# A change to a kernel

A Trainium2 kernel in Tile. Each change is traced through the code before it is run; then its result is given, and at the end why.

## The inputs

From the reference program:

~~~python
D_MODEL = 1024
BATCH = 1
SEQ = 1024
DEPTH = 1
MEM_LEN = 256
N_HEADS_MLA = 8
QK_NOPE_DIM = 64
QK_ROPE_DIM = 32
QK_HEAD_DIM = QK_NOPE_DIM + QK_ROPE_DIM
V_HEAD_DIM = 64
Q_LORA_RANK = 3 * D_MODEL // 8
KV_LORA_RANK = D_MODEL // 4
MLA_WIDTH = N_HEADS_MLA * V_HEAD_DIM
CONV_WIDTH = D_MODEL // 2
CONV_K = 3
N_HEADS_MEM = 4
MEM_HEAD_DIM = 128
MEM_WIDTH = N_HEADS_MEM * MEM_HEAD_DIM
N_BRANCH = 3
ROPE_BASE = 10000.0
Q_BLOCK = 128
EPS = 1e-6
IN_SIZES = (Q_LORA_RANK, KV_LORA_RANK, QK_ROPE_DIM,
            CONV_WIDTH, CONV_WIDTH, CONV_WIDTH,
            MEM_WIDTH,
            MLA_WIDTH, CONV_WIDTH, MEM_WIDTH,
            N_BRANCH * D_MODEL)
IN_WIDTH = sum(IN_SIZES)
kernel_name = 'hybrid_mla_shortconv_memxattn_encoder'
_drawn_inputs = setup_inputs
def setup_inputs(seed: int = 0) -> dict:
    key = jax.random.key(seed)
    ks = jax.random.split(key, 24)
    def nrm(k, shape, scale):
        return jax.random.normal(k, shape, jnp.float32) * scale
    def gain(k, shape):
        return 1.0 + 0.1 * jax.random.normal(k, shape, jnp.float32)
    x = nrm(ks[0], (BATCH, SEQ, D_MODEL), 1.0)
    mem = nrm(ks[1], (BATCH, MEM_LEN, D_MODEL), 1.0)
    offset = jax.random.randint(ks[2], (BATCH, 1), 0, 1024, dtype=jnp.int32)
    positions = jnp.arange(SEQ, dtype=jnp.int32)[None, :] + offset
    return {
        'x': x,
        'mem': mem,
        'positions': positions,
        'norm_g': gain(ks[3], (DEPTH, D_MODEL)),
        'w_in': nrm(ks[4], (DEPTH, D_MODEL, IN_WIDTH), D_MODEL ** -0.5),
        'b_gate': nrm(ks[5], (DEPTH, N_BRANCH * D_MODEL), 0.1),
        'q_norm_g': gain(ks[6], (DEPTH, Q_LORA_RANK)),
        'w_uq': nrm(ks[7], (DEPTH, Q_LORA_RANK, N_HEADS_MLA * QK_HEAD_DIM), Q_LORA_RANK ** -0.5),
        'kv_norm_g': gain(ks[8], (DEPTH, KV_LORA_RANK)),
        'w_ukv': nrm(ks[9], (DEPTH, KV_LORA_RANK, N_HEADS_MLA * (QK_NOPE_DIM + V_HEAD_DIM)), KV_LORA_RANK ** -0.5),
        'q_head_g': gain(ks[10], (DEPTH, QK_HEAD_DIM)),
        'k_head_g': gain(ks[11], (DEPTH, QK_HEAD_DIM)),
        'conv_w': nrm(ks[12], (DEPTH, CONV_K, CONV_WIDTH), CONV_K ** -0.5),
        'conv_b': nrm(ks[13], (DEPTH, CONV_WIDTH), 0.1),
        'mem_norm_g': gain(ks[14], (DEPTH, D_MODEL)),
        'w_mkv': nrm(ks[15], (DEPTH, D_MODEL, 2 * MEM_WIDTH), D_MODEL ** -0.5),
        'mem_q_g': gain(ks[16], (DEPTH, MEM_HEAD_DIM)),
        'mem_k_g': gain(ks[17], (DEPTH, MEM_HEAD_DIM)),
        'w_br_attn': nrm(ks[18], (DEPTH, MLA_WIDTH, D_MODEL), MLA_WIDTH ** -0.5),
        'w_br_conv': nrm(ks[19], (DEPTH, CONV_WIDTH, D_MODEL), CONV_WIDTH ** -0.5),
        'w_br_mem': nrm(ks[20], (DEPTH, MEM_WIDTH, D_MODEL), MEM_WIDTH ** -0.5),
        'w_out': nrm(ks[21], (DEPTH, D_MODEL, D_MODEL), D_MODEL ** -0.5),
    }
def setup_inputs(seed=0):
    import zlib
    import numpy as np
    out = dict(_drawn_inputs(seed))
    spreads = {}
    factors = {'b_gate': 4.716,
     'q_norm_g': 8.0,
     'kv_norm_g': 8.0,
     'q_head_g': 8.0,
     'k_head_g': 8.0,
     'mem_norm_g': 8.0,
     'mem_q_g': 8.0,
     'mem_k_g': 8.0,
     'conv_b': 6.672}
    for name, (base, spread) in spreads.items():
        noise = np.random.default_rng([zlib.crc32(name.encode()), seed]).standard_normal(out[name].shape)
        drawn = base * np.exp(spread * noise) if base else spread * noise
        out[name] = __import__('jax').numpy.asarray(drawn.astype(out[name].dtype))
    for name, factor in factors.items():
        out[name] = (out[name] * factor).astype(out[name].dtype)
    return out
~~~

## The kernel

This version passes the check below. Parts that the changes do not touch are left out, as marked.

~~~python
from contextlib import ExitStack
import numpy as np
import concourse.bass as bass
import concourse.tile as tile
from concourse import mybir
from concourse.masks import make_identity
F32 = mybir.dt.float32
F32R = mybir.dt.float32r
I32 = mybir.dt.int32
U16 = mybir.dt.uint16
AF = mybir.ActivationFunctionType
ALU = mybir.AluOpType
AX = mybir.AxisListType
PSUM = bass.MemoryType.PSUM
P = 128
LATE = (0, 1.5, 1.2)
RB = (1,30,46)
BP, BT, BW, BPP = 1,1,1,2
LQ, LT, LO = 1,1,0
MT = (16,16,16)
MP = (8,8,8)
LO_N = (3,1)
XB = 4
WE = "PPVPVPVP"
PD = [(0,0,0,0,0)]+[(0,0,0,0,0)]*2+[(9,9,9,9,9)]*5
PULLS = [0] * 8 + [60]
S = 1024
D = 1024
TB = S // P
KT = D // P
M = 256
H = 8
DN, DR, DH, DV = 64, 32, 96, 64
QL, KL = 384, 256
HM, DM = 4, 128
EPS = 1e-6
MAGIC = 12582912.0
NB = 256
def _turn_parts():
    from fractions import Fraction
    two_pi = Fraction("6.28318530717958647692528676655900576839433879875021164194988918461563281257241799725606965068")
    rest = 1 / two_pi
    parts = []
    for i in range(5):
        unit = Fraction(1, 2 ** (14 + 12 * i))
        q = rest / unit
        n = q.numerator // q.denominator
        parts.append(float(n * unit))
        rest -= n * unit
    return parts
def _halves(t, x):
    t = t.bitcast(U16)
    if len(t.shape) == 2:
        return t.rearrange("p (c h) -> p h c", h=2)[:, x]
    return t.rearrange("p a (c h) -> p h a c", h=2)[:, x]
def step(gen, n=10 ** 9):
    for _, _ in zip(range(n), gen):
        pass
class K:
    def __init__(self, tc, a):
        self.tc = tc
        self.nc = tc.nc
        self.a = a
    def split(self, raw, hi, lo, eng="P", eng_lo=None):
        nc = self.nc
        eng_lo = eng_lo or eng
        if eng == "P":
            nc.gpsimd.tensor_scalar(out=hi, in0=raw, scalar1=1.0, scalar2=1.0, op0=ALU.mult, op1=ALU.mult)
        elif eng == "A":
            nc.scalar.copy(hi, raw)
        else:
            nc.vector.tensor_copy(hi, raw)
        e = nc.gpsimd if eng_lo == "P" else nc.vector
        e.tensor_tensor(out=lo, in0=raw, in1=hi.bitcast(F32), op=ALU.subtract)
    def planes(self, src, pl, plt):
        n = pl.shape[-1]
        for x in range(2):
            self.nc.vector.tensor_copy(pl[:, x], _halves(src, x))
            self.turned = self.nc.sync.dma_start_transpose(plt[:, x], pl[:, x]).ins
    def words(self, out, plt):
        for x in range(2):
            self.nc.scalar.copy(_halves(out, x), plt[:, x])
    def evac(self, ps, hi, lo, scale=None):
        nc = self.nc
        if scale is None:
            nc.scalar.copy(hi, ps)
            nc.vector.tensor_tensor(out=lo, in0=ps, in1=hi.bitcast(F32), op=ALU.subtract)
        else:
            nc.scalar.activation(out=hi, in_=ps, func=AF.Copy, scale=scale)
            nc.vector.scalar_tensor_tensor(out=lo, in0=ps, scalar=scale, in1=hi.bitcast(F32), op0=ALU.mult, op1=ALU.subtract)
    def rstd(self, out, ssq, n):
        nc = self.nc
        k = ssq.shape[-1]
        nc.vector.tensor_scalar(out=out, in0=ssq, scalar1=1.0 / n, scalar2=EPS, op0=ALU.mult, op1=ALU.add)
        nc.gpsimd.tensor_tensor(out=out, in0=out, in1=self.nhalf[:, :k], op=ALU.pow)
    def mm3(self, out, lh, ll, rh, rl, f, e):
        mm = self.nc.tensor.matmul
        mm(out, lh, rh, start=f, stop=False)
        mm(out, lh, rl, start=False, stop=False)
        mm(out, ll, rh, start=False, stop=e)
    def pool(self, st, name, bufs=1, side="left", **k):
        return st.enter_context(self.tc.tile_pool(name=name, bufs=bufs, side=side, reuse_waits="tile", **k))
    def psum(self, st, name):
        return st.enter_context(self.tc.tile_pool(name=name, bufs=1, space=PSUM, reuse_waits="tile"))
    def run(self):
        tc, nc, a = self.tc, self.nc, self.a
        with ExitStack() as st:
            const = self.pool(st, "const")
            dram = st.enter_context(tc.tile_pool(name="dram", bufs=1, space=bass.MemoryType.DRAM))
            self.const = const
            self.ident = const.tile([P, P], F32, name="ident")
            make_identity(nc, self.ident)
            self.nhalf = const.tile([P, 8], F32, name="nhalf")
            nc.gpsimd.memset(self.nhalf, -0.5)
            nc.scalar.activation(out=const.tile([P, 8], F32, name="warm"), in_=self.nhalf, func=AF.Sin)
            sm = self.small = const.tile([P, 132], F32, name="small")
            self.gc, self.bg = sm[:, 0:8], sm[:, 8:32]
            self.cw = sm[:, 32:48].rearrange("p (c k) -> p c k", k=4)
            self.mg, self.hg = sm[:, 48:50], sm[:DH, 50:52]
            d = self.d = {}
            d["r"] = dram.tile([8, P, 3, S], F32, name="d_r")
            for n in ("ga", "gm"):
                d[n] = dram.tile([P, 4, S], F32, name="d_" + n)
            for n in ("oc", "om", "oa"):
                for x in "hl":
                    d[n + x] = dram.tile([P, 4, S], F32, name="d_%s%s" % (n, x))
            for n in "qk":
                d[n] = dram.tile([H, DH, 2, S], F32, name="d_" + n)
            d["v"] = dram.tile([P, TB, H, 2 * DV], F32, name="d_v")
            self.st = st
            self.s_o = st.enter_context(ExitStack())
            with ExitStack() as s2:
                sh = st.enter_context(ExitStack())
                hp = self.pool(sh, "hT")
                self.hh = hp.tile([P, KT, S], F32R, name="hh")
                self.hl = hp.tile([P, KT, S], F32R, name="hl")
# ... lines 137 to 139 left out
    def rope_tables(self, pool, pos, big, big2):
        nc, a, v = self.nc, self.a, self.nc.vector
        sh = [P, TB, 16]
        self.tabs = pool.tile([P, 2, 2, TB, 2, 16], F32, name="tabs")
        inv = self.small[:, 52:68]
        gr = self.small[:, 68:132].rearrange("p (i d) -> p i d", d=DR)
        gs = pool.tile([P, 2, DR], F32, name="gs")
        v.tensor_scalar_mul(gs[:, :, :16], gr[:, :, 16:], -1.0)
        v.tensor_copy(gs[:, :, 16:], gr[:, :, :16])
        posf = pool.tile([P, TB], F32, name="posf")
# ... lines 150 to 166 left out
        for i, part in enumerate(reversed(_turn_parts())):
# ... lines 168 to 170 left out
            yield
            v.scalar_tensor_tensor(out=f_ if i == 0 else n_, in0=h_, scalar=part, in1=n_, op0=ALU.mult, op1=ALU.subtract)
            yield
            if i:
# ... lines 175 to 195 left out
        sn, cs = hi, lo
        nc.scalar.activation(out=sn, in_=t, func=AF.Sin)
        nc.scalar.activation(out=cs, in_=n, func=AF.Sin)
        for i in range(2):
            for j, (tr, g) in enumerate(((cs, gr), (sn, gs))):
                v.tensor_tensor(out=self.tabs[:, i, j], in0=tr.unsqueeze(2).broadcast_to([P, TB, 2, 16]),
                                in1=g[:, i].rearrange("p (a b) -> p a b", a=2).unsqueeze(1).broadcast_to([P, TB, 2, 16]), op=ALU.mult)
                yield
    def phase1(self, sr):
        tc, nc, a, d = self.tc, self.nc, self.a, self.d
        v, gp = nc.vector, nc.gpsimd
        with ExitStack() as st:
            wk = self.pool(st, "wk0")
            sl = st.enter_context(ExitStack())
            wlp = self.pool(sl, "wlat", side="right")
            xp = self.pool(sl, "xp", side="right")
            s_ps = sl.enter_context(ExitStack())
            ps = self.psum(s_ps, "ps0")
            man = sl.enter_context(ExitStack())
            man.enter_context(tc.manual_schedule(engines={mybir.EngineType.PE}))
            gl = wlp.tile([P, QL + KL], F32, name="gl")
            wh = wlp.tile([P, KT, 672], F32R, name="wh")
            wl = wlp.tile([P, KT, 672], F32R, name="wl")
            X, HN, LT, KN, QN = {}, {}, {}, {}, {}
            def load_x1(tb):
                X[tb] = xp.tile([P, D], F32, name="raw", bufs=XB),
                nc.sync.dma_start(X[tb][0], a["x"][tb * P:(tb + 1) * P, :])
            def load_x2(tb):
                X[tb] += xp.tile([P, KT, P], F32, name="raw", bufs=XB),
                nc.sync.dma_start(X[tb][1], a["xt"][tb])
            def load_x(tb):
                load_x1(tb)
                load_x2(tb)
            def stA1(tb):
                x = X[tb][0]
                st1 = wk.tile([P, 2], F32, name="st1", bufs=3)
                nc.scalar.activation(out=x, in_=x, func=AF.Square, accum_out=st1[:, 0:1])
                self.rstd(st1[:, 1:2], st1[:, 0:1], D)
                rb = ps.tile([P, 4, P], F32, name="tr", bufs=2)[:, 0, :]
                nc.tensor.transpose(rb, st1[:, 1:2].broadcast_to([P, P]), self.ident)
                X[tb] += rb,
            def stA(tb, n=2):
                ts = slice(tb * P, (tb + 1) * P)
                if len(X[tb]) == 2:
                    stA1(tb)
                _, xt, rb = X.pop(tb)
                for g in range(n):
                    ks = range(g * KT // n, (g + 1) * KT // n)
                    c = slice(ks[0], ks[-1] + 1)
                    for kt in ks:
                        v.scalar_tensor_tensor(out=xt[:, kt, :], in0=xt[:, kt, :], scalar=self.gc[:, kt:kt + 1], in1=rb, op0=ALU.mult, op1=ALU.mult)
                    self.split(xt[:, c], self.hh[:, c, ts], self.hl[:, c, ts], "A", "V")
            def stB(*tbs, rb={}):
                acc = {}
                for tb in tbs:
                    t = [ps.tile([P, 512], F32, name=n, bufs=3) for n in ("pq", "pk")]
                    acc[tb] = t[0][:, :QL], t[1][:, :KL + DR]
                seq = [(kt + LATE[i] + 1.6 * (tb != tbs[0]), kt, i, tb) for kt in range(KT) for i in range(3) for tb in tbs]
                seq = [x[1:] for x in (sorted(seq) if len(tbs) > 1 else seq)]
                n = {tb: 0 for tb in tbs}
                for i, (kt, t, tb) in enumerate(seq):
                    if i in rb:
                        rb[i]()
                    ts = slice(tb * P, (tb + 1) * P)
                    lhs = (self.hl if t == 2 else self.hh)[:, kt, ts]
                    w = (wl if t == 1 else wh)[:, kt]
                    n[tb] += 1
                    for o, c in zip(acc[tb], (slice(0, QL), slice(QL, 672))):
                        nc.tensor.matmul(o, lhs, w[:, c], start=n[tb] == 1, stop=n[tb] == 3 * KT)
                for tb in tbs:
                    finB(tb, *acc[tb])
            def finB(tb, pq, pk):
                kro = wk.tile([P, 4, DR], F32, name="kro", bufs=TB)
                kp = kro[:, 0, :]
                nc.scalar.copy(kp, pk[:, KL:])
                s = wk.tile([P, 5], F32, name="st2", bufs=TB)
                ls = wk.tile([P, QL + KL], F32, name="ls", bufs=TB - 1)
                nc.scalar.activation(out=ls[:, :QL], in_=pq, func=AF.Square, scale=QL ** -0.5, accum_out=s[:, 0:1])
                nc.scalar.activation(out=ls[:, QL:], in_=pk[:, :KL], func=AF.Square, scale=KL ** -0.5, accum_out=s[:, 1:2])
                nc.scalar.activation(out=kro[:, 1, :], in_=kp, func=AF.Square, accum_out=s[:, 4:5])
                self.rstd(s[:, 2:4], s[:, 0:2], 1.0)
                v.scalar_tensor_tensor(out=ls[:, :QL], in0=pq, scalar=s[:, 2:3], in1=gl[:, :QL], op0=ALU.mult, op1=ALU.mult)
                v.scalar_tensor_tensor(out=ls[:, QL:], in0=pk[:, :KL], scalar=s[:, 3:4], in1=gl[:, QL:], op0=ALU.mult, op1=ALU.mult)
                HN[tb] = (ls, kro, s[:, 4:5])
            def stC(tb):
                ls = HN[tb][0]
                hi = wk.tile([P, 5, P], F32R, name="lath", bufs=2)
                lo = wk.tile([P, 5, P], F32R, name="latl", bufs=2)
                for c0, n in ((0, 3), (3, 2)):
                    tr = ps.tile([P, 4, P], F32, name="tr", bufs=2)
                    for j in range(n):
                        nc.tensor.transpose(tr[:, j, :], ls[:, (c0 + j) * P:(c0 + j + 1) * P], self.ident)
                    self.evac(tr[:, :n, :], hi[:, c0:c0 + n, :], lo[:, c0:c0 + n, :])
                LT[tb] = (hi, lo)
            def stD(tb):
                hi, lo = LT.pop(tb)
                _, kro, spe = HN.pop(tb)
                kp = kro[:, 0, :]
                tabs = self.tabs
# ... lines 295 to 298 left out
                pv = ps.tile([P, 4, 2, DV], F32, name="mm", bufs=3)
                for k in range(2):
                    self.mm3(pv, hi[:, 3 + k, :], lo[:, 3 + k, :], wkh[:, k, 512:], wkl[:, k, 512:], k == 0, k == 1)
                vst = wd.tile([P, 4, 4, DV], F32R, name="vst")
# ... lines 303 to 305 left out
                pk = ps.tile([P, H, DN], F32, name="mm", bufs=3)
                for k in range(2):
                    self.mm3(pk, hi[:, 3 + k, :], lo[:, 3 + k, :], wkh[:, k, :512], wkl[:, k, :512], k == 0, k == 1)
                kn = KN[tb] = wd.tile([P, H, DH], F32, name="kn")
                sq = wd.tile([P, H, DN], F32, name="sq")
                nc.scalar.activation(out=sq, in_=pk, func=AF.Square)
                s = wd.tile([P, 2 * H], F32, name="kst", bufs=2)
                v.tensor_reduce(out=s[:, :H], in_=sq, axis=AX.X, op=ALU.add)
                v.tensor_scalar_add(s[:, :H], s[:, :H], spe)
                self.rstd(s[:, H:], s[:, :H], DH)
                v.tensor_tensor(out=kn[:, :, :DN], in0=pk, in1=s[:, H:].unsqueeze(2).broadcast_to([P, H, DN]), op=ALU.mult)
                v.tensor_tensor(out=kn[:, :, DN:], in0=kro[:, 3, :].unsqueeze(1).broadcast_to([P, H, DR]),
                                 in1=s[:, H:].unsqueeze(2).broadcast_to([P, H, DR]), op=ALU.mult)
                self.pull(PD[tb][1])
                qn = QN[tb] = wd.tile([P, H, DH], F32, name="qn")
                s = wd.tile([P, 2 * H], F32, name="qst", bufs=2)
                pqs = []
                for g in range(2):
                    pq = ps.tile([P, 4, DH], F32, name="mm", bufs=3)
                    pqs.append(pq)
                    for k in range(3):
                        self.mm3(pq, hi[:, k, :], lo[:, k, :], wqh[:, k, g * 384:(g + 1) * 384], wql[:, k, g * 384:(g + 1) * 384], k == 0, k == 2)
                    hs = slice(4 * g, 4 * g + 4)
                    sq = wd.tile([P, H, DN], F32, name="sq").rearrange("p a b -> p (a b)")[:, :4 * DH].rearrange("p (a b) -> p a b", b=DH)
                    nc.scalar.activation(out=sq, in_=pq, func=AF.Square)
                    rs = slice(H + 4 * g, H + 4 * g + 4)
                    v.tensor_reduce(out=s[:, hs], in_=sq, axis=AX.X, op=ALU.add)
                    self.rstd(s[:, rs], s[:, hs], DH)
                    self.pull(PD[tb][2 + g])
                    v.tensor_tensor(out=qn[:, hs, :], in0=pq, in1=s[:, rs].unsqueeze(2).broadcast_to([P, 4, DH]), op=ALU.mult)
                rb = wd.tile([P, H, DN], F32, name="sq")[:, :, :DR]
                tab = lambda i, j: self.tabs[:, 0, i, tb, j, :].unsqueeze(1).broadcast_to([P, H, 16])
                gp.tensor_tensor(out=rb[:, :, :16], in0=qn[:, :, DN + 16:], in1=tab(1, 0), op=ALU.mult)
                gp.tensor_tensor(out=rb[:, :, 16:], in0=qn[:, :, DN:DN + 16], in1=tab(1, 1), op=ALU.mult)
                gp.tensor_tensor(out=qn[:, :, DN:], in0=qn[:, :, DN:],
                                 in1=self.tabs[:, 0, 0, tb].rearrange("p a b -> p (a b)").unsqueeze(1).broadcast_to([P, H, DR]), op=ALU.mult)
                gp.tensor_tensor(out=qn[:, :, DN:], in0=qn[:, :, DN:], in1=rb, op=ALU.add)
            def stE(tb):
                for N, n in ((KN, "k"), (QN, "q")):
                    src, pl = N[tb], self.pl[n]
                    t = N[tb] = wd.tile([P, 2, H, P], U16, name="plt", bufs=1)
                    for x in range(2):
                        v.tensor_copy(pl[:, x, :, :DH], _halves(src, x))
                        nc.sync.dma_start_transpose(t[:, x], pl[:, x].rearrange("p a b -> p (a b)"))
            def stF(tb):
                ts = slice(tb * P, (tb + 1) * P)
                for src, dst, i in ((KN.pop(tb), d["k"], 1), (QN.pop(tb), d["q"], 0)):
                    for g in range(2):
                        hs = slice(4 * g, 4 * g + 4)
                        w = wd.tile([DH, 4, P], F32, name="pw", bufs=2)
                        for x in range(2):
                            nc.scalar.copy(_halves(w, x), src[:DH, x, hs])
                        t = wd.tile([DH, 4, 2, P], F32R, name="qkt", bufs=2)
                        self.evac(w, t[:, :, 0, :], t[:, :, 1, :], self.hg[:, i:i + 1])
                        for x in range(2):
                            nc.sync.dma_start(dst[4 * g:4 * g + 4, :, x, ts].rearrange("h d s -> d h s"), t[:, :, x, :].bitcast(F32))
            s_stg = st.enter_context(ExitStack())
            stg = self.pool(s_stg, "stg")
            def load_w(kt):
                raw = stg.tile([P, 672], F32, name="sw", bufs=KT)
                nc.sync.dma_start(raw, a["w_lat"][:, kt, :])
                return raw
            warm = ps.tile([P, 4, P], F32, name="tr", bufs=2)
            for i in range(24):
                nc.tensor.transpose(warm[:, i % 4, :], self.ident, self.ident)
            raws = []
            load_x1(0)
            load_x2(0)
            nc.sync.dma_start(self.small, a["small"])
            raws.append(load_w(0))
            load_x1(1)
            raws.append(load_w(1))
            load_x2(1)
            raws.append(load_w(2))
            raws.append(load_w(3))
            raws.append(load_w(4))
            raws.append(load_w(5))
            raws.append(load_w(6))
            raws.append(load_w(7))
            pos = wk.tile([P, TB], I32, name="pos")
            nc.sync.dma_start(pos, a["positions"])
            nc.sync.dma_start(gl, a["lat_g"].partition_broadcast(P))
            load_x(2)
            stA(0, 4)
            for kt in range(KT):
                self.split(raws[kt], wh[:, kt, :], wl[:, kt, :], "A", WE[kt])
            load_x(3)
            stB(0, 1, rb={RB[0]: lambda: stA(1, 4), RB[1]: lambda: stA(2), RB[2]: lambda: stA(3)})
            for t in range(2, TB):
                if t + 2 < TB:
                    load_x(t + 2)
                    stB(t, rb={12: lambda: stA(t + 2)})
                else:
                    stB(t)
                if t == 4:
                    big = xp.tile([P, D], F32, name="raw", bufs=XB)
                    step(self.rope_tables(wk, pos, big[:, :768], big[:, 768:]))
                if t == 2:
                    s_stg.close()
                    wp = self.pool(st, "wu")
                    wkh = wp.tile([P, 2, 1024], F32R, name="wkh")
                    wkl = wp.tile([P, 2, 1024], F32R, name="wkl")
                    wqh = wp.tile([P, 3, 768], F32R, name="wuqh")
                    wql = wp.tile([P, 3, 768], F32R, name="wuql")
                    up = [(a["w_ukv"], wkh, wkl, k) for k in range(2)] + [(a["w_uq"], wqh, wql, k) for k in range(3)]
                if t >= TB - 5 + 0 and up:
                    src, h_, l_, k = up.pop(0)
                    n = src.shape[-1]
                    raw = xp.tile([P, D], F32, name="raw", bufs=XB)
                    nc.sync.dma_start(raw[:, :n], src[:, k])
                    self.split(raw[:, :n], h_[:, k], l_[:, k], "A", "P")
                if t == TB - 2:
                    stC(0)
# ... lines 419 to 426 left out
            self.mm = lambda hf: ps.tile([P, 512], F32, name="fm", bufs=3)
            wd = self.pool(st, "wk1")
            self.pl = {n: wd.tile([P, 2, H, P], U16, name="pl" + n) for n in "kq"}
# ... lines 430 to 442 left out
    def dense(self, items):
        nc = self.nc
        raws, ws = {}, {}
        def load(i):
            if i < len(items) and i not in raws:
                raws[i] = items[i].get("raw") or self.wp.tile([P, 1024], F32, name="wraw", bufs=2)
                nc.sync.dma_start(raws[i], items[i]["src"])
        def split(i):
            if i < len(items):
                dst = items[i].get("dst")
                if dst is None:
                    dst = [self.wp.tile([P, 1024], F32R, name=n, bufs=2) for n in ("whi", "wlo")]
                load(i)
                self.split(raws[i], dst[0], dst[1], *items[i].get("eng", "P"))
                ws[i] = dst
        load(0)
# ... lines 459 to 461 left out
        i = -1
        while i + 1 < len(items):
            i += 1
            split(i + 1)
            load(i + 2)
            wh, wl = ws.pop(i)
            if "body" in items[i]:
                yield from items[i]["body"](wh, wl)
    def feat(self, fin):
        def body(wh, wl):
            mm = self.nc.tensor.matmul
            for hf in range(2):
                c = slice(hf * 512, hf * 512 + 512)
                o = self.mm(hf)
                for k in range(KT):
                    w1, w2 = wh[:, k * P:(k + 1) * P], wl[:, k * P:(k + 1) * P]
                    mm(o, w1, self.hh[:, k, c], start=k == 0, stop=False)
                    yield
                    mm(o, w1, self.hl[:, k, c], start=False, stop=False)
                    yield
                    mm(o, w2, self.hh[:, k, c], start=False, stop=k == KT - 1)
                    if k == KT - 1:
                        fin(hf, c, o)
                    yield
        return body
    def pull(self, n=10 ** 9):
        for _ in range(n):
            try:
                next(self.gen)
            except StopIteration:
                return
            self.pulled += 1
    def pull_to(self, n):
        self.pull(n - self.pulled)
    def conv_items(self, wk):
        nc, a, d, v = self.nc, self.a, self.d, self.nc.vector
        items = []
        for c in range(4):
            T = {}
            def f_c(hf, cs, o, T=T):
                if hf == 0:
                    T["cc"] = wk.tile([P, S], F32, name="cc", bufs=1)
                    T["z"] = wk.tile([P, S + 2], F32, name="z", bufs=1)
                nc.scalar.copy(T["cc"][:, cs], o)
            def f_u(hf, cs, o, T=T, c=c):
                z, cw = T["z"], self.cw
                v.tensor_tensor(out=z[:, 1 + hf * 512:513 + hf * 512], in0=o, in1=T["cc"][:, cs], op=ALU.mult)
                if hf == 1:
                    nc.gpsimd.memset(z[:, 0:1], 0.0)
                    nc.gpsimd.memset(z[:, S + 1:S + 2], 0.0)
                    t = T["t"] = wk.tile([P, S], F32, name="t", bufs=1)
                    v.tensor_scalar(out=t, in0=z[:, 0:S], scalar1=cw[:, c, 0:1], scalar2=cw[:, c, 3:4], op0=ALU.mult, op1=ALU.add)
                    v.scalar_tensor_tensor(out=t, in0=z[:, 1:S + 1], scalar=cw[:, c, 1:2], in1=t, op0=ALU.mult, op1=ALU.add)
                    v.scalar_tensor_tensor(out=t, in0=z[:, 2:S + 2], scalar=cw[:, c, 2:3], in1=t, op0=ALU.mult, op1=ALU.add)
            def f_b(hf, cs, o, T=T):
                v.tensor_tensor(out=T["t"][:, cs], in0=o, in1=T["t"][:, cs], op=ALU.mult)
            def f_g(hf, cs, o, T=T, c=c):
                t = T["t"]
                if hf == 0:
                    T["sg"] = wk.tile([P, S], F32, name="csg", bufs=1)
                sg = T["sg"]
                nc.scalar.activation(out=sg[:, cs], in_=o, func=AF.Sigmoid)
                v.tensor_tensor(out=sg[:, cs], in0=o, in1=sg[:, cs], op=ALU.mult)
                v.tensor_tensor(out=t[:, cs], in0=t[:, cs], in1=sg[:, cs], op=ALU.mult)
                if hf == 1:
                    oh = wk.tile([P, S], F32R, name="coh", bufs=1)
                    ol = wk.tile([P, S], F32R, name="col", bufs=1)
# ... lines 529 to 534 left out
    def gate_items(self, name, base):
        nc, a, d, v = self.nc, self.a, self.d, self.nc.vector
        items = []
        for c in range(4):
            T = {}
            def fin(hf, cs, o, T=T, c=c):
                if hf == 0:
                    T["sg"] = self.wp.tile([P, S], F32, name="sg", bufs=3)
                sg = T["sg"]
                nc.scalar.activation(out=sg[:, cs], in_=o, func=AF.Sigmoid)
                v.tensor_tensor(out=sg[:, cs], in0=o, in1=sg[:, cs], op=ALU.mult)
                if hf == 1:
                    nc.sync.dma_start(d[name][:, c, :], sg)
            items.append(dict(src=a["w_feat"][base + c], body=self.feat(fin)))
        return items
    def r_items(self):
        nc, a, d = self.nc, self.a, self.d
        items = []
        for f in range(8):
            for b in range(3):
                T = {}
                def fin(hf, cs, o, T=T, f=f, b=b):
                    if hf == 0:
                        T["sg"] = self.wp.tile([P, S], F32, name="sg", bufs=3)
                    nc.scalar.activation(out=T["sg"][:, cs], in_=o, func=AF.Identity, bias=self.bg[:, b * 8 + f:b * 8 + f + 1])
                    if hf == 1:
                        nc.sync.dma_start(d["r"][f, :, b, :], T["sg"])
                items.append(dict(src=a["w_feat"][24 + b * 8 + f], body=self.feat(fin)))
        return items
    def phase2(self, st, sh):
        tc, nc, a, d = self.tc, self.nc, self.a, self.d
        v = nc.vector
        with ExitStack() as sm:
            mp = self.pool(sm, "mp", side="right")
            mt = M // P
            self.mk = [mp.tile([P, HM, M], F32R, name="mk" + x) for x in "hl"]
            self.mv = [mp.tile([P, mt, HM * DM], F32R, name="mv" + x) for x in "hl"]
            with ExitStack() as s2:
                self.ps = self.psum(s2, "ps1")
                self.nmm = 3
                self.mm = lambda hf: self.ps.tile([P, 512], F32, name="mm", bufs=self.nmm)
                with ExitStack() as s3:
# ... lines 577 to 582 left out
                    wq_t = [wq.tile([P, KT, 512], F32R, name="wq" + x) for x in "hl"]
# ... lines 584 to 611 left out
    def br_items(self):
# ... lines 613 to 617 left out
        def ahead(n):
            while n > len(sigs) and todo:
                f, b = todo.pop(0)
                t = self.wp.tile([P, S], F32, name="sg", bufs=3)
                nc.sync.dma_start(t, d["r"][f, :, b, :])
                nc.scalar.activation(out=t, in_=t, func=AF.Sigmoid)
                sigs[f, b] = t
        self.ahead = ahead
        items = []
        for g, b, n in order:
            def body(wh, wl, g=g, b=b, n=n):
                mm = nc.tensor.matmul
                rh, rl = self.o[n]
                for x in range(2):
                    f = 2 * g + x
                    ahead(2)
                    sig = sigs.pop((f, b))
                    first, last = [[x[1] for x in order if x[0] == g][j] == b for j in (0, 2)]
                    if first:
                        acc[f] = (self.acc2 if f in (2, 3) else self.accp).tile([P, S], F32, name="acc", bufs=2)
                    for hf in range(2):
                        for l, j in zip(self.lo, LO_N):
                            step(l, j)
                        c = slice(hf * 512, hf * 512 + 512)
                        o = self.mm(hf)
                        for k in range(4):
# ... lines 644 to 649 left out
                            if k == 3:
                                if first:
                                    v.tensor_tensor(out=acc[f][:, c], in0=o, in1=sig[:, c], op=ALU.mult)
                                else:
                                    v.tensor_tensor(out=sig[:, c], in0=o, in1=sig[:, c], op=ALU.mult)
                                    v.tensor_tensor(out=acc[f][:, c], in0=acc[f][:, c], in1=sig[:, c], op=ALU.add)
# ... lines 656 to 660 left out
    def mem_norm(self, wk):
        nc, a, v = self.nc, self.a, self.nc.vector
        gb = wk.tile([P, D], F32, name="mgb")
        nc.sync.dma_start(gb, a["mem_norm_g"].partition_broadcast(P))
        for t_ in range(M // P):
            ts = slice(t_ * P, (t_ + 1) * P)
            x = wk.tile([P, D], F32, name="mx")
            nc.sync.dma_start(x, a["mem"][ts, :])
            xs = wk.tile([P, D], F32, name="mxs")
            s1 = wk.tile([P, 2], F32, name="ms1", bufs=2)
            nc.scalar.activation(out=xs, in_=x, func=AF.Square, accum_out=s1[:, 0:1])
            self.rstd(s1[:, 1:2], s1[:, 0:1], D)
            v.scalar_tensor_tensor(out=xs, in0=x, scalar=s1[:, 1:2], in1=gb, op0=ALU.mult, op1=ALU.mult)
            self.pull(24)
            for g in range(2):
                tr = self.ps.tile([P, 4, P], F32, name="tr1", bufs=1)
                for j in range(4):
                    kt = 4 * g + j
                    nc.tensor.transpose(tr[:, j, :], xs[:, kt * P:(kt + 1) * P], self.ident)
                self.evac(tr, self.mh[:, 4 * g:4 * g + 4, ts], self.ml[:, 4 * g:4 * g + 4, ts])
                self.pull(12)
    def mkv_items(self, wk):
        nc, a = self.nc, self.a
        self.mh = wk.tile([P, KT, M], F32R, name="mh")
        self.ml = wk.tile([P, KT, M], F32R, name="ml")
        self.pm = [self.ps.tile([P, 2, 512], F32, name="pm", bufs=2) for _ in range(M // P)]
        items = []
        for kt in range(KT):
            def body(wh, wl, kt=kt):
                f, e = kt == 0, kt == KT - 1
                for t_ in range(M // P):
                    ts = slice(t_ * P, (t_ + 1) * P)
                    for lhs, w, s_, e_ in ((self.mh, wh, f, False), (self.mh, wl, False, False), (self.ml, wh, False, e)):
                        for hf in range(2):
                            nc.tensor.matmul(self.pm[t_][:, hf, :], lhs[:, kt, ts], w[:, hf * 512:hf * 512 + 512], start=s_, stop=e_)
                            yield
            items.append(dict(src=a["w_mkv"][:, kt, :], body=body))
        return items
    def mem_kv_a(self, wk):
        self.mkn = []
        for t_ in range(M // P):
            self.evac(self.pm[t_][:, 1, :], self.mv[0][:, t_, :], self.mv[1][:, t_, :])
            kn = wk.tile([P, HM, DM], F32, name="mkn", bufs=2)
            self.head_norm(wk, kn, self.pm[t_][:, 0, :].rearrange("p (h d) -> p h d", d=DM), HM, DM)
            self.mkn.append(kn)
    def mem_kv_b(self, wk):
        nc = self.nc
        for t_ in range(M // P):
            ts = slice(t_ * P, (t_ + 1) * P)
            tr = self.ps.tile([P, 4, P], F32, name="tr1", bufs=1)
            for h in range(HM):
                nc.tensor.transpose(tr[:, h, :], self.mkn[t_][:, h, :], self.ident)
            self.evac(tr, self.mk[0][:, :, ts], self.mk[1][:, :, ts], self.mg[:, 1:2])
            self.pull(12)
    def head_norm(self, wk, out, ps, nh, dh):
        nc = self.nc
        sq = wk.tile([P, nh, dh], F32, name="hsq", bufs=1)
        nc.scalar.activation(out=sq, in_=ps, func=AF.Square)
        s = wk.tile([P, 2 * nh], F32, name="hst", bufs=3)
        nc.vector.tensor_reduce(out=s[:, :nh], in_=sq, axis=AX.X, op=ALU.add)
        self.rstd(s[:, nh:], s[:, :nh], dh)
        nc.vector.tensor_tensor(out=out, in0=ps, in1=s[:, nh:].unsqueeze(2).broadcast_to([P, nh, dh]), op=ALU.mult)
    def mem_attn(self, st, wq, swq):
        tc, nc, a, d = self.tc, self.nc, self.a, self.d
        v, ps = nc.vector, self.ps
# ... lines 726 to 728 left out
        QN, QT, PR, PT = {}, {}, {}, {}
        def q(tb):
            ts = slice(tb * P, (tb + 1) * P)
            pq = ps.tile([P, 512], F32, name="mm", bufs=3)
            for kt in range(KT):
                self.mm3(pq, self.hh[:, kt, ts], self.hl[:, kt, ts], wq[0][:, kt, :], wq[1][:, kt, :], kt == 0, kt == KT - 1)
            QN[tb] = wk.tile([P, HM, DM], F32, name="qn", bufs=1)
            self.head_norm(wk, QN[tb], pq.rearrange("p (h d) -> p h d", d=DM), HM, DM)
            QN[tb] = turn(QN[tb].rearrange("p h d -> p (h d)"), 512)
        def turn(x, n):
            pl = wk.tile([P, 2, n], U16, name="pl%d" % n, bufs=BP)
            plt = wk.tile([P, 2, n // P, P], U16, name="plt%d" % n, bufs=BT)
            self.planes(x, pl, plt)
            return plt
        def back(plt, n):
            w = wk.tile([P, n // P, P], F32, name="pw", bufs=BW) if n == S else wk.tile([P, S // P, P], F32, name="pw", bufs=BW)[:, :n // P]
            self.words(w, plt)
            return w
        def qt(tb):
            QT[tb] = (wk.tile([P, HM, P], F32R, name="qh"), wk.tile([P, HM, P], F32R, name="ql"))
            self.evac(back(QN.pop(tb), 512), *QT[tb], self.mg[:, 0:1])
        def sm(tb):
            qh, ql = QT.pop(tb)
            s = ps.tile([P, HM, M], F32, name="s")
            for h in range(HM):
                self.mm3(s[:, h, :], qh[:, h, :], ql[:, h, :], self.mk[0][:, h, :], self.mk[1][:, h, :], True, True)
            mx = wk.tile([P, 4 * HM], F32, name="mx4", bufs=3)
            v.tensor_reduce(out=mx[:, 0:HM], in_=s, axis=AX.X, op=ALU.max)
            v.tensor_scalar_mul(mx[:, HM:2 * HM], mx[:, 0:HM], -sc)
            p = wk.tile([P, HM, M], F32, name="p", bufs=BPP)
            for h in range(HM):
                nc.scalar.activation(out=p[:, h, :], in_=s[:, h, :], func=AF.Exp, scale=sc, bias=mx[:, HM + h:HM + h + 1], accum_out=mx[:, 2 * HM + h:2 * HM + h + 1])
            v.reciprocal(mx[:, 3 * HM:], mx[:, 2 * HM:3 * HM])
            nc.gpsimd.tensor_tensor(out=p, in0=p, in1=mx[:, 3 * HM:].unsqueeze(2).broadcast_to([P, HM, M]), op=ALU.mult)
            PR[tb] = turn(p.rearrange("p h m -> p (h m)"), S)
        def t(tb):
            blk, j = divmod(tb, NB // P)
            js = slice(j * P, (j + 1) * P)
            w = back(PR.pop(tb), S)
            if j == 0:
                PT[blk] = [[wk.tile([P, 2, mt, NB], F32R, name="pt" + x) for x in "hl"] for _ in range(2)]
            for g in range(2):
                self.evac(w[:, 4 * g:4 * g + 4].rearrange("p (h k) c -> p h k c", h=2), PT[blk][g][0][:, :, :, js], PT[blk][g][1][:, :, :, js])
        def o(blk):
            bs = slice(blk * NB, (blk + 1) * NB)
            pts = PT.pop(blk)
            for g in range(2):
                gs = slice(2 * g, 2 * g + 2)
                gm = wk.tile([P, 2, NB], F32, name="gm", bufs=1)
                nc.sync.dma_start(gm, d["gm"][:, gs, bs])
                po = ps.tile([P, 2, NB], F32, name="po")
# ... lines 780 to 785 left out
                oh = wk.tile([P, 2, NB], F32R, name="omh", bufs=1)
                ol = wk.tile([P, 2, NB], F32R, name="oml", bufs=1)
# ... lines 788 to 791 left out
        for i in range(TB + 2):
# ... lines 793 to 799 left out
            if i == TB:
                with tc.issue_after(self.turned):
                    self.load_q(0)
                    self.load_head(0)
                    self.load_q(1)
            self.pull((MP if i < TB else MT)[0])
            if 0 <= i - LQ < TB:
                sm(i - LQ)
            self.pull((MP if i < TB else MT)[1])
            if 0 <= i - LQ - LT < TB:
                t(i - LQ - LT)
            self.pull((MP if i < TB else MT)[2])
            b = i - LQ - LT - LO - 1
            if b >= 0 and b % 2 == 0 and b // 2 < TB // 2:
                o(b // 2)
    def open_heads(self):
        self.HD = {}
        self.s_kvq = self.st.enter_context(ExitStack())
        self.kvq = self.pool(self.s_kvq, "kvq", bufs=2)
        self.QB = {}
    def load_head(self, h):
        if h >= H:
            return
        nc, d, kp = self.nc, self.d, self.kvq
        k = kp.tile([DH, 2, S], F32R, name="k")
        vv = kp.tile([P, TB, 2 * DV], F32R, name="v")
        nc.sync.dma_start(k.bitcast(F32), d["k"][h])
        nc.sync.dma_start(vv.bitcast(F32), d["v"][:, :, h, :])
        self.HD[h] = (k, vv)
    def load_q(self, u):
        h, c = divmod(u, S // NB)
        if h < H:
            q = self.QB[u] = self.kvq.tile([DH, 2, NB], F32R, name="q", bufs=3)
            self.nc.sync.dma_start(q.bitcast(F32), self.d["q"][h][:, :, c * NB:(c + 1) * NB])
    def mla(self, st, sh):
        tc, nc, a, d = self.tc, self.nc, self.a, self.d
        v, ps = nc.vector, self.ps
        sc = DH ** -0.5
        nj = NB // P
        NBLK = S // NB
# ... lines 840 to 845 left out
        def sm(i):
# ... lines 847 to 850 left out
            q = self.QB[i // nj]
            ts = slice(i % nj * P, (i % nj + 1) * P)
            s = ps.tile([P, S], F32, name="s", bufs=2)
            for qi, ki, s_, e_ in ((0, 0, True, False), (0, 1, False, False), (1, 0, False, True)):
                for hf in range(2):
                    c = slice(hf * 512, hf * 512 + 512)
                    nc.tensor.matmul(s[:, c], q[:, qi, ts], k[:, ki, c], start=s_, stop=e_)
            mx = wk.tile([P, 4], F32, name="mx", bufs=4)
            v.reduce_max(out=mx[:, 0:1], in_=s, axis=AX.X)
            v.tensor_scalar_mul(mx[:, 1:2], mx[:, 0:1], -sc)
            p = wk.tile([P, S], F32, name="p", bufs=2)
            nc.scalar.activation(out=p, in_=s, func=AF.Exp, scale=sc, bias=mx[:, 1:2], accum_out=mx[:, 2:3])
            v.reciprocal(mx[:, 3:4], mx[:, 2:3])
            nc.gpsimd.tensor_scalar(out=p, in0=p, scalar1=mx[:, 3:4], scalar2=1.0, op0=ALU.mult, op1=ALU.mult)
            pl = wk.tile([P, 2, S], U16, name="pl", bufs=2)
            PL[i] = wk.tile([P, 2, TB, P], U16, name="plt", bufs=3)
# ... lines 867 to 869 left out
        def t(i):
            u, j = divmod(i, nj)
            js = slice(j * P, (j + 1) * P)
            if j == 0:
                PT[u] = [wk.tile([P, TB, NB], F32R, name="pt" + x) for x in "hl"]
            pl = PL.pop(i).rearrange("p h a b -> p h (a b)")
            p = wk.tile([P, TB, P], F32, name="pw", bufs=2)
            pw = halves(p.rearrange("p a b -> p (a b)"))
            nc.scalar.copy(pw[:, 0], pl[:, 0])
            nc.scalar.copy(pw[:, 1], pl[:, 1])
            self.split(p, PT[u][0][:, :, js], PT[u][1][:, :, js], "P", "V")
        def pv(u):
            h, blk = divmod(u, NBLK)
            bs = slice(blk * NB, (blk + 1) * NB)
            vv = HD[h][1]
            pth, ptl = PT.pop(u)
            po = ps.tile([P, NB], F32, name="po")
            for kb in range(TB):
                nc.tensor.matmul(po, vv[:, kb, :], pth[:, kb, :], start=kb == 0, stop=False)
            for kb in range(TB):
                nc.tensor.matmul(po, vv[:, kb, :], ptl[:, kb, :], start=False, stop=kb == TB - 1)
            pr, od = divmod(h, 2)
            if od == 0 and blk == 0:
                cur["o"] = wk.tile([P, S], F32, name="o", bufs=1)
            o = cur["o"]
            a0, b0 = (0, 64) if od == 0 else (64, 0)
            tmp = wk.tile([P, NB], F32, name="otmp")
            nc.scalar.copy(tmp[a0:a0 + 64, :], po[b0:b0 + 64, :])
            v.tensor_tensor(out=o[a0:a0 + 64, bs], in0=po[a0:a0 + 64, :], in1=tmp[a0:a0 + 64, :], op=ALU.add)
            if od == 1:
                gp = nc.gpsimd
                oh = wk.tile([P, NB], F32R, name="oah")
                ol = wk.tile([P, NB], F32R, name="oal")
                ga = wk.tile([P, NB], F32, name="ga")
# ... lines 904 to 908 left out
        N = H * TB
        r_end = 1248 + 24 * 48
        rest = 72
        for i in range(N + 7):
# ... lines 913 to 923 left out
            if 0 <= i - 3 < N:
                t(i - 3)
            self.pull(n - n // 2 if i < N else n)
        wk_s.close()
        self.alloc_o(self.pool(self.st, "oc", side="right"), "oc")
# ... lines 929 to 934 left out
    def alloc_o(self, pool, n):
        self.o[n] = [pool.tile([P, 4, S], F32R, name=n + x) for x in "hl"]
    def load_o(self, n):
        for k in range(4):
            for t, x in zip(self.o[n], "hl"):
                self.tc.keep_in_program_order(self.nc.sync.dma_start(t[:, k, :].bitcast(F32), self.d[n + x][:, k, :]))
                yield
    def open_out(self):
        self.accp = self.pool(self.st, "acc")
        self.alloc_o(self.pool(self.s_o, "om"), "om")
        self.lo = [self.load_o("om")]
    def phase3(self, st):
# ... lines 947 to 949 left out
        with ExitStack() as s2:
            yp = self.pool(st, "y", side="right")
            self.y = [[yp.tile([P, S], F32R, name="y%d%s" % (f, x)) for x in "hl"] for f in range(6)]
# ... lines 953 to 961 left out
            self.y += [[yp.tile([P, S], F32R, name="y%d%s" % (f, x)) for x in "hl"] for f in (6, 7)]
# ... lines 963 to 966 left out
        for f in range(8):
            raw = wp.tile([P, S], F32, name="wraw", bufs=2)
            nc.sync.dma_start(raw, a["w_out"][:, f, :])
            hi, lo = (wo_p.tile([P, D], F32R, name="wo%d%s" % (f, x)) for x in "hl")
            self.split(raw, hi, lo, *("AV" if f % 2 else "PP"))
            wo.append((hi, lo))
        def load_xr(tb):
            x = self.accp.tile([P, D], F32, name="acc", bufs=2) if tb % 4 < 2 else wp.tile([P, D], F32, name="sg", bufs=3)
            nc.sync.dma_start(x, a["x"][tb * P:(tb + 1) * P, :])
            return x
        def fin(tb, c, po, x):
            v.tensor_tensor(out=x[:, c], in0=po, in1=x[:, c], op=ALU.add)
            nc.sync.dma_start(a["out"][tb * P:(tb + 1) * P, c], x[:, c])
        def mm(po, f, tb, c):
            ts = slice(tb * P, (tb + 1) * P)
            self.mm3(po, self.y[f][0][:, ts], self.y[f][1][:, ts], wo[f][0][:, c], wo[f][1][:, c], f == 0, f == 7)
        half = [slice(0, 512), slice(512, 1024)]
        xs = [load_xr(tb) for tb in range(4)]
        po = [[ps.tile([P, 512], F32, name="mm", bufs=8) for _ in half] for _ in range(4)]
# ... lines 986 to 991 left out
        for tb in range(4, TB):
            x = load_xr(tb)
            n = 512 if tb < TB - 1 else 256
            for c0 in range(0, D, n):
                c = slice(c0, c0 + n)
                o = ps.tile([P, 512], F32, name="mm", bufs=8)[:, :n]
# ... lines 998 to 1000 left out
_SHAPES = {
# ... lines 1002 to 1035 left out
def kernel(**inputs):
# ... lines 1037 to 1040 left out
    for name, arr in layout(inputs).items():
        assert arr.shape == _SHAPES[name]
        arrays["in_" + name] = arr
        aps[name] = nc.dram_tensor("in_" + name, arr.shape, mybir.dt.from_np(arr.dtype), kind="ExternalInput").ap()
    out = nc.dram_tensor("out_0_dram", (1, S, D), F32, kind="ExternalOutput").ap()
# ... lines 1046 to 1051 left out
~~~

## The check

Each version is built for the chip and then run in the instruction-level simulator with its race detector on. The run must end, and the outputs must be finite and agree with the reference within bounds. A version can fail by a data race, a semaphore race, a deadlock, NaN or inf, wrong values, a read of memory that it has not written, or a refusal by the build. The simulator fills memory that was never written with NaN and refuses most reads of bytes that still belong to an earlier tile. Tile gives a tile its slot at its first write; tiles of one tag take their slots in the order in which the code first writes them, while other ready work may be reordered; a deadlock over slots is found when the kernel is built.

## Change 1, to the kernel above

~~~diff
--- before.py
+++ after.py
@@ -112,6 +112,8 @@
             make_identity(nc, self.ident)
             self.nhalf = const.tile([P, 8], F32, name="nhalf")
             nc.gpsimd.memset(self.nhalf, -0.5)
+            self.ones = const.tile([P, 1], F32, name="ones")
+            nc.gpsimd.memset(self.ones, 1.0)
             nc.scalar.activation(out=const.tile([P, 8], F32, name="warm"), in_=self.nhalf, func=AF.Sin)
             sm = self.small = const.tile([P, 132], F32, name="small")
             self.gc, self.bg = sm[:, 0:8], sm[:, 8:32]
@@ -221,24 +223,34 @@
                 X[tb] = xp.tile([P, D], F32, name="raw", bufs=XB),
                 nc.sync.dma_start(X[tb][0], a["x"][tb * P:(tb + 1) * P, :])
             def load_x2(tb):
-                X[tb] += xp.tile([P, KT, P], F32, name="raw", bufs=XB),
-                nc.sync.dma_start(X[tb][1], a["xt"][tb])
+                X[tb] = X.get(tb, ()) + (xp.tile([P, KT, P], F32, name="raw", bufs=XB),)
+                nc.sync.dma_start(X[tb][-1], a["xt"][tb])
             def load_x(tb):
                 load_x1(tb)
                 load_x2(tb)
             def stA1(tb):
                 x = X[tb][0]
+                tr = ps.tile([P, 4, P], F32, name="tr", bufs=2)
                 st1 = wk.tile([P, 2], F32, name="st1", bufs=3)
-                nc.scalar.activation(out=x, in_=x, func=AF.Square, accum_out=st1[:, 0:1])
-                self.rstd(st1[:, 1:2], st1[:, 0:1], D)
-                rb = ps.tile([P, 4, P], F32, name="tr", bufs=2)[:, 0, :]
+                ssq = st1[:, 0:1]
+                if len(X[tb]) > 1:
+                    nc.scalar.activation(out=x, in_=x, func=AF.Square, accum_out=ssq)
+                else:
+                    sq = xp.tile([P, KT, P], F32, name="raw", bufs=XB)
+                    ssq = tr[:, 1, 0:1]
+                    for g in range(2):
+                        c = slice(4 * g, 4 * g + 4)
+                        nc.scalar.activation(out=sq[:, c], in_=x[:, c], func=AF.Square)
+                        for kt in range(4 * g, 4 * g + 4):
+                            nc.tensor.matmul(ssq, sq[:, kt, :], self.ones, start=kt == 0, stop=kt == KT - 1)
+                self.rstd(st1[:, 1:2], ssq, D)
+                rb = tr[:, 0, :]
                 nc.tensor.transpose(rb, st1[:, 1:2].broadcast_to([P, P]), self.ident)
-                X[tb] += rb,
+                X[tb] = X[tb][-1], rb
             def stA(tb, n=2):
                 ts = slice(tb * P, (tb + 1) * P)
-                if len(X[tb]) == 2:
-                    stA1(tb)
-                _, xt, rb = X.pop(tb)
+                stA1(tb)
+                xt, rb = X.pop(tb)
                 for g in range(n):
                     ks = range(g * KT // n, (g + 1) * KT // n)
                     c = slice(ks[0], ks[-1] + 1)
@@ -373,7 +385,6 @@
             load_x2(0)
             nc.sync.dma_start(self.small, a["small"])
             raws.append(load_w(0))
-            load_x1(1)
             raws.append(load_w(1))
             load_x2(1)
             raws.append(load_w(2))
~~~

### Trace

1. Hunks in order.
 - `run`: a new const tile `ones` [P,1], 4 bytes per partition, set by a gpsimd memset.
 - `load_x2`: builds `X[tb]` from `X.get(tb, ())` and loads into `X[tb][-1]`.
 - `stA1`: takes its `tr` PSUM tile (2 KiB, one bank) first. With one entry in `X[tb]` it takes a new `raw` tile `sq`, squares the transposed x into it, and sums by 8 one-column matmuls into `tr[:, 1, 0:1]`; `rstd` then reads PSUM.
 - `stA`: always calls `stA1` and unpacks two entries.
 - Load sequence: `load_x1(1)` is removed, so only tb=1 takes the new path.

2. `ones`: the memset writes all 128 partitions and one column before any use, and the use is a moving operand [128,1]. It sits in the const pool, whose growth is tiny. Nobody else writes it, so the read is of written bytes.

3. Bookkeeping of `X`. For tb=0, `load_x1(0)` gives (x,), `load_x2(0)` gives (x, xt), and `X[0][-1]` is xt. For tb=1, `X.get(1, ())` is empty, so X[1] = (xt,). For tb=2..7, `load_x` gives (x, xt). `stA1` leaves `X[tb][-1], rb`, which is (xt, rb), and `xt, rb = X.pop(tb)` matches. In stA1(1), `x = X[1][0]` is xt with shape [P, KT, P], so `x[:, c]` is [P,4,P], as is `sq[:, c]`. Shapes agree.

4. Arithmetic of the new sum. `sq[:, kt, :]` has the feature on the partitions and 128 tokens as columns. With `ones` as moving operand the output is [128 tokens, 1]; eight kt steps sum 1024 features, `start` at kt 0 and `stop` at kt 7. `rstd` with D then gives the same statistic as the Square with accumulator. xt stays unmodified, since Square goes to `sq`. Values are right if it runs.

5. PSUM of the same `tr` bank: could the transpose into `tr[:, 0, :]` spoil the sum? The Trainium skill's PSUM page says a first matmul clears written-bits over the whole bank, not data. The sum is closed before, and `rstd` has read `ssq` into `st1` before the transpose, which reads `st1`. That dependency orders the two. VectorE reading one PSUM input is legal, and the pow on gpsimd works on `st1` in SBUF only. This suspicion closes.

6. `tr` slots, two: warm, tr(0), tr(1), tr(2), tr(3). tr(1) takes the slot of `warm`; tr(2) needs tr(0), freed when stA(0)'s scalar_tensor_tensor reads are done. No new hold here.

7. `raw` slots, XB = 4. Before the change the first writes in code order were x0, xt0, x1, xt1, x2, xt2, x3, xt3. x2 took x0's slot, xt2 could take xt0's, x3 could take x1's once Square(1) had run, and xt3 took xt1's after stA(1). Nothing in stA(1) took a further `raw` tile.

8. After the change the code order is: x0, xt0, xt1 from the initial loads; x2, xt2 from `load_x(2)` before `stA(0, 4)`; x3, xt3 from `load_x(3)` before `stB(0, 1, ...)`; and only then `sq`, from `RB[0] = 1` inside stB, where `stA(1, 4)` is called. Slots: x0, xt0, xt1, x2 fill the four. xt2 takes the slot freed by x0 after Square(0). x3 takes the slot freed by xt0 after the splits of stA(0). Now the four slots hold xt1, x2, xt2, x3. The next first write is xt3, then `sq`.

9. Which of these four can be freed for xt3?
 - xt1: its last accesses are the scale and split in stA(1), which need rb(1), hence `st1` of tb=1, hence the matmuls, hence `sq`. `sq` is first written after xt3, being of the same tag and later in code. So xt1 waits on xt3.
 - x2: its last access is the Square in stA1(2), `accum_out=ssq` with `ssq = st1[:, 0:1]`. Its inputs are loaded, so could it be moved ahead?

10. Tag `st1`, bufs=3: tiles for tb 0, 1, 2 have slots in plenty. But first writes of one tag go in code order. For tb=1 the first write of `st1` is now `self.rstd(st1[:, 1:2], ssq, D)`, because the sum goes to PSUM. For tb=2 it is the Square. So Square(2) must follow rstd(1), which needs the matmuls on `sq`. Therefore x2 is not freed before `sq` is written. Under the old code `st1(1)` was first written by Square(1), which needed nothing but x1.

11. The other two holders. xt2 is freed by stA(2), which needs rb(2) and so Square(2). x3 is freed by Square(3), whose `st1` comes after that of tb=2. Both hang on the same link.

12. The cycle: xt3's DMA waits for a `raw` slot; every `raw` slot waits, directly or through the order of `st1`, on `sq`; `sq` waits behind xt3 in tag order. Can PE order or ScalarE reordering open it? The matmuls of stB(0,1) touch hh, hl, wh, wl and PSUM, none of which frees a `raw` tile, and the later `raw` users come after xt3. Nothing opens it.

13. Remaining places. The weight tiles `sw` have KT = 8 slots of their own and do not enter the cycle. Some later lines of this routine are left out; they follow stB(0,1) and cannot free a slot earlier.

14. Weighing: the numerics, shapes, bank use and engines of the new path close. The slot cycle among xt3, `sq`, xt1 and, through `st1`, x2 is met on every schedule that keeps tag order. Forecast: the build finds a deadlock over slots. The residual doubt is whether the order over `st1` binds Square(2) as stated; if it did not, x2 and x3 would free two slots and the run would go on.

Verdict before the run: it deadlocks (chance of passing: 10 in 100).

### Result

The version deadlocked.

~~~text
DeadlockException: Deadlock detected!
Tile raw_204 (needed by I-205, InstDMACopy from kernel.py::227) is waiting for a slot of tag 'raw' (without tag= or offset=, a tile's tag is its name) of pool 'xp' (bufs=4); all of that tag's slots are held by raw_143, raw_160, raw_162, raw_202.
If the tiles on a line above must be live at the same time, raise bufs= for their tag or give some of them another tag.
  line 1058, in kernel: with tile.TileContext(nc, schedule_with_timeline_sim=True) as tc:
~~~

## Trying a fix

Steps 8 to 12 found this fault: raw_204, needed by I-205 at kernel.py::227, is xt3, and raw_143, raw_160, raw_162, raw_202 fill `bufs=4` as xt1, x2, xt2, x3. With `sq` on the four slots and the order over `st1` as it is, the repair must let `sq` be written before x3 and xt3.

~~~diff
--- before.py
+++ after.py
@@ -401,6 +401,5 @@
             for kt in range(KT):
                 self.split(raws[kt], wh[:, kt, :], wl[:, kt, :], "A", WE[kt])
-            load_x(3)
-            stB(0, 1, rb={RB[0]: lambda: stA(1, 4), RB[1]: lambda: stA(2), RB[2]: lambda: stA(3)})
+            stB(0, 1, rb={RB[0]: lambda: (stA(1, 4), load_x(3)), RB[1]: lambda: stA(2), RB[2]: lambda: stA(3)})
             for t in range(2, TB):
                 if t + 2 < TB:
~~~

First writes become xt1, x2, xt2, `sq`, x3, xt3. `sq` takes the slot that xt0 frees after stA(0), and x3 and xt3 reuse slots that `sq`, xt1 or x2 free. The load still precedes stA(3) at index 46 of 48. No space is added. The remaining risk is the untested sum in PSUM beside the transpose in one bank, whose accesses appear ordered through `st1`. Chance of passing: 88 in 100.

The patched version passed the check.

The run confirms that writing `sq` before x3 and xt3 ends the deadlock; the patched version was not run on a chip. It also passes the sum in PSUM that the forecast called untested. The patch cures the fault for the check and keeps the whole change. It gives up the early place of `load_x(3)`: both loads now come behind `sq` in tag order. The "must" before the patch holds only while `sq` shares the four slots and Square(2) has to follow rstd(1) through `st1`: a tag of its own for `sq`, or slots enough for xt1, x2, xt2, x3, xt3 and `sq` together, would break this cycle too, if the space allowed it.

## Why change 1 failed

The rule is the one stated with the check: tiles of one tag are first written in code order, so a tile may not wait for a slot that only a later tile of its tag can free. Before the change, Square(1) worked in place on x1 and wrote its `st1` at once. Nothing in `stA(1)` claimed another `raw` slot, so x1, and later xt1, could be freed without any later load.

On a chip. The build stops while the instructions are being ordered, so no program exists and nothing reaches a chip.

The trace in hindsight. Steps 8 to 12 decided it and hold. Step 10 supplied the less obvious edge, that Square(2) follows rstd(1) through `st1`. Step 7 is too definite about the old code: Square(2) could free x2 without waiting for the rest of `stA(1)`, so the printed lines do not fix that xt3 took xt1's slot. The verdict did not rest on this.

The deadlock settles step 14's doubt as far as it can: x2 and x3 still held their slots, so no Square had released them. The message does not itself name the `st1` edge. The pass of the patched version bears out the closed points on values and on the shared `tr` bank, since nothing of that path was altered. Step 13 sets aside left-out lines, and nothing rested on them.

To carry over. When a change makes a late tile share a tag with prefetched loads, list the first writes of that tag in code order and check, for each tile that has to wait for a slot, that some holder can be freed without that tile or a later one of the tag. Include the order that other tags, here `st1`, impose when a tile's first writer changes.
